# A change to a kernel

A Trainium2 kernel in raw Bass. Each change is traced through the code before it is run; then its result is given, and at the end why.

## The inputs

From the reference program:

~~~python
D_MODEL = 1024
BATCH = 1
SEQ = 512
DEPTH = 1
DEC_BATCH = 8
DEC_SEQ = 4
PAST_LEN = 2048
PAGE_SIZE = 128
HEAD_DIM = 64
ATTN_WIDTH = D_MODEL // 2
ATTN_HEADS = ATTN_WIDTH // HEAD_DIM
SSM_WIDTH = D_MODEL - ATTN_WIDTH
SSM_GROUP_CH = 16
SSM_GROUPS = SSM_WIDTH // SSM_GROUP_CH
SSM_STATE = 64
WINDOWS = (128, 512, 2048)
DILATIONS = (1, 4, 16)
MAX_WINDOW = 2048
N_BUCKETS = 32
MAX_EXACT = 16
BUCKET_MAX_DIST = 2048
N_EXPERT_GROUPS = 4
EXPERTS_PER_GROUP = 4
EXPERT_TOP_K = 2
D_EXPERT = 512
NORM_EPS = 1e-6
DT_MIN = 1e-3
DT_MAX = 1e-1
F32 = jnp.float32
kernel_name = "hymba_dilated_s5_hmoe_step"
~~~

The reference program's inputs, by name, type and shape:

~~~text
x_prompt: float32 [1, 512, 1024]
x_sample: float32 [8, 4, 1024]
c_prompt: float32 [1, 1024]
c_sample: float32 [8, 1024]
cache_k: float32 [1, 8, 2048, 8, 64]
cache_v: float32 [1, 8, 2048, 8, 64]
state_ssm_re: float32 [1, 8, 32, 64]
state_ssm_im: float32 [1, 8, 32, 64]
rel_bias: float32 [32, 8]
ada_w: float32 [1, 1024, 6144]
ada_b: float32 [1, 6144]
norm1_g: float32 [1, 1024]
w_in: float32 [1, 1024, 2048]
ssm_a_re: float32 [1, 32, 64]
ssm_a_im: float32 [1, 32, 64]
ssm_log_dt: float32 [1, 32]
ssm_b_re: float32 [1, 32, 64, 16]
ssm_b_im: float32 [1, 32, 64, 16]
ssm_c_re: float32 [1, 32, 16, 64]
ssm_c_im: float32 [1, 32, 16, 64]
ssm_d: float32 [1, 32, 16]
glu_a: float32 [1, 32, 16, 16]
glu_b: float32 [1, 32, 16, 16]
attn_out_g: float32 [1, 512]
ssm_out_g: float32 [1, 512]
w_out: float32 [1, 1024, 1024]
norm2_g: float32 [1, 1024]
router_g_w: float32 [1, 1024, 4]
router_g_b: float32 [1, 4]
router_e_w: float32 [1, 4, 1024, 4]
router_e_b: float32 [1, 4, 4]
w_gate: float32 [1, 4, 4, 1024, 512]
w_up: float32 [1, 4, 4, 1024, 512]
w_down: float32 [1, 4, 4, 512, 1024]
final_norm_g: float32 [1024]
~~~

## The kernel

This version passes the check below. Parts that the changes do not touch are left out, as marked.

~~~python
from contextlib import ExitStack
import numpy as np
import concourse.bass as bass
from concourse import mybir
F32 = mybir.dt.float32
U32 = mybir.dt.uint32
I32 = mybir.dt.int32
ALU = mybir.AluOpType
ACT = mybir.ActivationFunctionType
AX = mybir.AxisListType
P = 128
D = 1024
KD = D // P
SEQ = 512
NSEQ, TDEC = 8, 4
NS = NSEQ * TDEC
NTOK = SEQ + NS
HALF = NTOK // 2
TW = [P] * (SEQ // P) + [NS]
NT = len(TW)
QT = SEQ // P
HEADS, DH = 8, 64
AW = HEADS * DH
NC = NSEQ + 1
PAST = 2048
WINDOWS, DILATIONS = (128, 512, 2048), (1, 4, 16)
BUCKETS, MAX_EXACT = 32, 16
GRP, GC, ST = 32, 16, 64
STT = GRP * ST // P
# ... lines 30 to 38 left out
CK = len(CROWS)
CB = CK // P
DK = CK + NS
SLOT = 4096
R1 = 4
R2 = 6
N_ADA, N_WIN = 12, 4
IT_ADA, IT_WIN = 0, N_ADA
IT_OH = IT_WIN + N_WIN
# ... lines 48 to 65 left out
def _constants():
# ... lines 67 to 77 left out
    for g in range(2):
        seq = 4 * g + p // 32
        tok = np.arange(NS)
# ... lines 81 to 93 left out
    cols, at = {}, 0
# ... lines 95 to 112 left out
NPAR = _at
# ... lines 114 to 120 left out
def build(nc, I, O):
    ctx = ExitStack()
    with ctx:
        _build(nc, I, O, ctx)
def _build(nc, I, O, ctx):
    B0 = 16512
    def at(name, shape, off, dt=F32):
        assert off % 32 == 0 and B0 + off + 4 * int(np.prod(shape[1:])) <= 229368, name
        return nc.alloc_sbuf_tensor_at(name, shape, dt, offset=B0 + off)
    def sem(name):
        return ctx.enter_context(nc.semaphore(name))
    RING, E, C, SM = 0, 65536, 98304, 98304 + 6656
    HT, QK, V, U = 106496, 123904, 141312, 151552
    TAB, W = 160256, 176640
    ring = [at(f"ring{i}", [P, SLOT], RING + 16384 * i) for i in range(R1)]
    bt = [at("bt_re", [P, STT, P], E), at("bt_im", [P, STT, P], E + 8192)]
    ct = [at("ct_re", [P, STT, 32], E + 16384), at("ct_im", [P, STT, 32], E + 18432)]
    s5_at = [[E + 20480 + 2048 * i for i in range(6)],
             [QK + 2048 * i for i in range(4)] + [V + 2048 * i for i in range(2)]]
    xr, xi, gr, gi, hr, hi = [[at(f"s5_{n}{b}", [P, 4, CH], s5_at[b][i]) for b in range(2)]
                              for i, n in enumerate(("xr", "xi", "gr", "gi", "hr", "hi"))]
    ering = [at(f"ering{i}", [P, SLOT], RING + 16384 * i) for i in range(R2)]
    NCC = CONST.shape[1]
    assert NCC * 4 <= 6656, NCC
    const = at("const", [P, NCC], C)
    def cst(name, rows=P):
        a, b = CCOL[name]
        return const[0:rows, a:b]
    sm_at = [SM]
    def small(name, cols, rows=P, dt=F32):
        t = at(name, [rows, cols], sm_at[0], dt)
        sm_at[0] += (4 * cols + 31) // 32 * 32
        assert sm_at[0] <= HT, name
        return t
    mag, cth, sth = small("mag", 16), small("cth", 16), small("sth", 16)
    ctab33 = small("tab33", 8, BUCKETS + 1)
# ... lines 157 to 159 left out
    ctmp = small("ctmp", 16)
    stat = small("stat", 64)
    dstat = small("dstat", 64)
    rssm = small("rssm", 8)
    nbias = small("nbias", 2 * NS)
# ... lines 165 to 176 stand in the diff
    cosT, sinT = at("cosT", [P, STT, CH], TAB), at("sinT", [P, STT, CH], TAB + 8192)
    xt = at("xt", [P, 2, D], W)
    hb = at("hb", [P, 2, D], W + 8192)
    par = at("par", [P, NPAR], W + 8192)
    bbr, bbi = at("bbr", [P, STT, GC], W + 8192 + 2304), at("bbi", [P, STT, GC], W + 8192 + 3328)
    bt1, bt2 = at("bt1", [P, STT, GC], W + 8192 + 4352), at("bt2", [P, STT, GC], W + 8192 + 5376)
    pr = at("pr", [P, 20, 16], W + 8192 + 6400)
    assert NPAR * 4 <= 2304 and 6400 + 1280 <= 8192
    modP, modS = at("modP", [P, 2, D], W + 16384), at("modS", [NS, 2, D], W + 24576)
    bpad = [at("bpad_re", [P, STT, P], W + 16384), at("bpad_im", [P, STT, P], W + 24576)]
    cT, cE, cS = [at(n, [P, KD, NC], W + 32768 + 288 * i) for i, n in enumerate(("cT", "cE", "cS"))]
# ... lines 188 to 201 left out
    padT = at("padT", [BUCKETS + 1, 4, P], W + 27904)
    x2 = at("x2", [P, NT, D], QK)
    mod3P = at("mod3P", [P, 3, D], QK + 20480)
    mod3S = at("mod3S", [NS, 3, D], TAB)
    xt3 = at("xt3", [P, 2, D], W)
    h2 = at("h2", [P, 2, D], W + 8192)
    pt1, pt2 = at("pt1", [P, 2, D], W + 16384), at("pt2", [P, D], W + 24576)
    rw = at("rw", [P, KD, 20], W + 28672)
    rb = at("rb", [1, 20], W + 29312)
    rt_at = [TAB + 12288]
    def rt(name, shape, dt=F32):
# ... lines 213 to 218 left out
    lg = rt("logits", [P, NT, 20])
    g4a, g4b, g4c = [rt(n, [P, NT, 4]) for n in ("g4a", "g4b", "g4c")]
# ... lines 221 to 248 left out
    fgain = at("fgain", [P, D], QK + 20480)
    yg = at("yg", [P, NT, 2, D], RING)
    fo = at("fo", [P, 2, D], W + 16384)
    ps = nc.alloc_psum_tensor("ps", [P, 8, 512], F32)
    mod_d = nc.dram_tensor("mod_d", [NC, 6 * D], F32).ap()
    g_d = nc.dram_tensor("g_d", [HEADS, 640], F32).ap()
    h2_d = nc.dram_tensor("h2_d", [NTOK, D], F32).ap()
    y_d = nc.dram_tensor("y_d", [NTILE * P, D], F32).ap()
    made = {}
    def s(name):
        if name not in made:
            made[name] = sem("s_" + name)
        return made[name]
    rfull = [sem(f"ring_full{i}") for i in range(R1)]
    efull = [sem(f"ering_full{i}") for i in range(R2)]
    s_x = [sem(f"x_full{i}") for i in range(2)]
    s_modst = [sem(f"mod_stored{i}") for i in range(2)]
# ... lines 266 to 272 left out
    def wait_item(eng, i):
        eng.wait_ge(rfull[i % R1], 16 * (i // R1 + 1))
    def used(eng, i):
        if i < IT_WIN:
            eng.wait_ge(s("ada"), i + 1)
        elif i < IT_OH:
# ... lines 279 to 283 left out
        elif i == IT_OH:
# ... lines 285 to 287 left out
            eng.wait_ge(s("dS") if c < 4 else s("dOp"), 4 * g + c % 4 + 1)
        else:
            eng.wait_ge(s("woS"), NT)
    def tok(j):
        return slice(j * P, j * P + TW[j])
# ... lines 293 to 308 stand in the diff
            r = ring[i % R1]
            if i < IT_WIN:
                c = i - IT_ADA
                dst, src = r[:, :].rearrange("p (k n) -> p k n", k=KD), ada_v[:, :, 512 * c:512 * (c + 1)]
            elif i < IT_OH:
                c = i - IT_WIN
                dst, src = r[:, :].rearrange("p (k n) -> p k n", k=KD), win_v[:, :, 512 * c:512 * (c + 1)]
            elif i == IT_OH:
                dst, src = r[0:BUCKETS + 1, 0:TDEC * DK], I["oh_decode"]
            elif i < IT_WO:
                g, m = divmod(i - IT_KV, 8)
                n = 4 * g + m % 4
                dst, src = r[:, 0:4 * CK], I["cache_v" if m >= 4 else "cache_k"][n]
            else:
                c = i - IT_WO
                dst, src = r[:, :].rearrange("p (k n) -> p k n", k=KD), wo_v[:, :, 512 * c:512 * (c + 1)]
            sp.dma_start(dst, src).then_inc(rfull[i % R1], 16)
        def x_tile(j):
# ... lines 327 to 349 stand in the diff
        sp.wait_ge(s("z"), 24)
        for h in range(HEADS):
            if h == 2:
                item(IT_KV + 2)
                item(IT_KV + 3)
            if h >= 2:
                sp.wait_ge(s("S"), QT * (h - 1))
            sp.dma_start(toep[:, h % 2, :], bass.AP(g_d.tensor, 640 * h, [[1, P], [1, SEQ]]))\
                .then_inc(s_toep[h % 2], 16)
        for i in range(IT_KV + 4, N_ITEMS):
            item(i)
        sp.wait_ge(s("gluo"), QT + 1)
# ... lines 362 to 367 stand in the diff
            sp.dma_start(mod3S[t:NS:TDEC, :, :], mod_d[1:NC, 2 * D:5 * D].rearrange("a (v n) -> a v n", v=3))\
              .then_inc(s("mod3"), 16)
        sp.wait_ge(s("attT"), NT)
        sp.wait_ge(s("ssmst"), 32)
        sp.dma_start(rw[:, :, :], I["router_w"]).then_inc(s("mod3"), 16)
        sp.dma_start(rb[:, :], I["router_b"]).then_inc(s("mod3"), 16)
        for j in range(NT):
            if j >= 2:
                sp.wait_ge(s("x2"), j - 1)
            sp.dma_start(xt3[0:TW[j], j % 2, :], I["x"][tok(j), :]).then_inc(s_x3[j % 2], 16)
        done = (s("egate"), s("eup"), s("ey"))
        def expert(e, u):
            for w, (name, k) in enumerate((("w_gate", KD), ("w_up", KD), ("w_down", FE // P))):
                yield (w, ering[3 * u + w][:, :].rearrange("p (k n) -> p k n", k=k),
                       I[name][bass.ds(e, 1)].rearrange("a (k p) n -> p (a k) n", p=P))
        for u in range(2):
            for w, dst, src in expert(u, u):
# ... lines 385 to 389 left out
                sp.dma_start(dst, src).then_inc(efull[m], 16)
        with sp.Fori(1, NE // 2) as i:
            for u in range(2):
                for w, dst, src in expert(2 * i + u, u):
                    sp.wait_ge(done[w], 2 * i + (u - 1))
                    sp.dma_start(dst, src).then_inc(efull[3 * u + w], 16)
        sp.wait_ge(s("eid"), 1)
        pairs = sp.value_load(npair[0:1, 0:1], min_val=0, max_val=EXTRA // 2)
        with sp.Fori(0, EXTRA // 2) as i:
            with sp.If(pairs > i):
                for u in range(2):
                    e = sp.value_load(eidi[0:1, bass.ds(2 * i + u, 1)], min_val=0, max_val=NE - 1)
                    for w, dst, src in expert(e, u):
                        sp.wait_ge(done[w], 2 * i + (NE + u - 1))
                        sp.dma_start(dst, src).then_inc(efull[3 * u + w], 16)
        sp.wait_ge(s("statest"), 16)
        sp.wait_ge(s("kvst"), 48)
        sp.wait_ge(s("ssmst"), 32)
        for b in range(2):
            sp.wait_ge(s_fst[b], 16 * ((NT - b + 1) // 2))
# ... lines 410 to 439 stand in the diff
        for t in range(TDEC):
            for n in range(4):
                ins = pool.tensor_copy(padT[:, t, 32 * n + t:32 * n + 32:TDEC], ctab33[:, :])
                o(ins)
# ... lines 444 to 447 left out
        for h in range(HEADS):
# ... lines 449 to 456 left out
        pool.dma_start(h0v(gr[0]), I["h0_re"]).then_inc(s("h0"), 16)
        pool.dma_start(h0v(gi[0]), I["h0_im"]).then_inc(s("h0"), 16)
# ... lines 459 to 474 left out
        for n, a in enumerate((hr, hi)):
# ... lines 476 to 478 left out
        pool.wait_ge(s("sq"), NT + 1)
        pool.dma_start(glu[:, 0, :, :], I["glu_a"]).then_inc(s("glul"), 16)
        pool.dma_start(glu[:, 1, :, :], I["glu_b"]).then_inc(s("glul"), 16)
        pool.dma_start(y_d[NE * P:NTILE * P, :], I["zero"].partition_broadcast(EXTRA * P)).then_inc(s("yzero"), 16)
        pool.dma_start(O["ssm_s"], states[:, :]).then_inc(s("statest"), 16)
        pool.wait_ge(s("kvst"), 48)
        for i in range(16):
# ... lines 486 to 488 left out
            cs, sn = cosT[:, tq, :], sinT[:, tq, :]
# ... lines 490 to 513 left out
        for j in range(NT):
            w = TW[j]
# ... lines 516 to 523 left out
            pool.dma_start(h2_d[tok(j), :], h2[0:w, j % 2, :]).then_inc(s_h2st[j % 2], 16)
# ... lines 525 to 543 left out
        for j in range(NT):
            w = TW[j]
# ... lines 546 to 549 left out
        for j in range(NT):
            w = TW[j]
            g2 = mod3P[0:w, 1, :] if j < QT else mod3S[0:w, 0, :]
            pool.wait_ge(s("endld"), 96)
            pool.wait_ge(s("ysum"), j + 1)
            a = yg[0:w, j, 0, :]
            pool.tensor_tensor(a, a, g2, ALU.mult).then_inc(s("ygate"), 1)
    @block.scalar
    def _(act):
# ... lines 559 to 603 stand in the diff
            dst = qkT[:, 4 * kind + c, 0:HALF] if kind < 2 else uT[:, c, 0:HALF]
            f(dst, ps[:, z % 2, 0:HALF], ACT.Copy, scale=DH ** -0.5 if kind == 0 else 1.0).then_inc(s("za"), 1)
        act.wait_ge(s("za"), 12)
        act.wait_ge(s("zd"), 12)
        act.wait_ge(s("ve"), NT)
# ... lines 609 to 611 left out
        for st in range(HEADS * QT):
# ... lines 613 to 618 left out
            f(Sb[:, st % 2, 0:m], ps[:, st % 2, 0:m], ACT.Exp, bias=stat[:, 26 + st % 2:27 + st % 2],
              accum_out=stat[:, 28 + st % 2:29 + st % 2]).then_inc(s("P"), 1)
# ... lines 621 to 623 left out
            f(PTs[:, st % 2, 0:m], ps[:, 2 + st % 2, 0:m], ACT.Copy).then_inc(s("ptr"), 1)
        act.wait_ge(s("att"), HEADS * QT)
        for j in range(QT):
            ins = f((Sb, PTs)[j // 2][:, j % 2, :], att[:, j, :], ACT.Square, accum_out=stat[:, j:j + 1])
        ins.then_inc(s("sq"), 1)
        act.wait_ge(s("rin"), NT + 1)
        f(stat[:, 16:16 + QT], stat[:, 8:8 + QT], ACT.Sqrt).then_inc(s("rt"), 1)
        def gelu_in(n, w):
            act.wait_ge(s("yread"), n + 1)
            f(y2[:, :, 0:w], yd[:, :, 0:w], ACT.Square).then_inc(s("ysq"), 1)
# ... lines 634 to 639 left out
        def dec_exp(g):
            act.wait_ge(s("dSm"), g + 1)
            f(dP[:, :], dP[:, :], ACT.Exp, bias=dstat[:, 4:5], accum_out=dstat[:, 5:6]).then_inc(s("dP"), 1)
# ... lines 643 to 645 left out
            f(dPT[:, 4:7, :], ps[:, 3, 0:3 * P].rearrange("p (a b) -> p a b", a=3), ACT.Copy)
            f(dPT[0:NS, 7, :], ps[0:NS, 3, 3 * P:4 * P], ACT.Copy).then_inc(s("dPta"), 1)
        def wo_a(j):
# ... lines 649 to 652 left out
            f(pt1[0:w, j % 2, :].rearrange("p (a b) -> p a b", a=2), ps[0:w, 0:2, :], ACT.Copy).then_inc(s("woa"), 1)
# ... lines 654 to 665 left out
        f(ps[0:NS, 5, :], att[0:NS, QT, :], ACT.Square, accum_out=stat[0:NS, QT:NT]).then_inc(s("sq"), 1)
        act.wait_ge(s("rin"), NT + 2)
        f(stat[0:NS, 16 + QT:16 + NT], stat[0:NS, 8 + QT:8 + NT], ACT.Sqrt).then_inc(s("rt"), 1)
        gelu_gate(4, CH)
        act.wait_ge(s("ssin"), 1)
        f(dstat[:, 24:24 + NT], dstat[:, 16:16 + NT], ACT.Sqrt).then_inc(s("ssrt"), 1)
        for j in range(NT):
# ... lines 673 to 675 left out
            if j >= 2:
                act.wait_ge(s("hTp"), 2 * (NT + j - 1))
                act.wait_ge(s_h2st[j % 2], 16 * (j // 2))
            f(h2[0:w, j % 2, :], x2[0:w, j, :], ACT.Square,
              accum_out=stat[0:w, j:j + 1]).then_inc(s("sq"), 1)
            act.wait_ge(s("rin"), NT + 3 + j)
            f(stat[0:w, 16 + j:17 + j], stat[0:w, 8 + j:9 + j], ACT.Sqrt).then_inc(s("rt"), 1)
            act.wait_ge(s("hTp"), 2 * (NT + j) + 1)
            f(h2T[:, 0:4, tok(j)], ps[:, 6, 0:4 * w].rearrange("p (a b) -> p a b", a=4), ACT.Copy)\
                .then_inc(s("hTa"), 1)
        act.wait_ge(s("h"), 2 * NT)
        act.wait_ge(s("x2"), NT)
        act.dma_start(mod3P[:, 1, :], mod_d[0:1, 5 * D:6 * D].partition_broadcast(P)).then_inc(s("endld"), 16)
        for t in range(TDEC):
            act.dma_start(mod3S[t:NS:TDEC, 0, :], mod_d[1:NC, 5 * D:6 * D]).then_inc(s("endld"), 16)
        act.dma_start(fgain[:, :], I["final_g"].partition_broadcast(P)).then_inc(s("endld"), 16)
# ... lines 692 to 695 left out
        def rows(t, u):
            act.wait_ge(s("xgp"), t + 1)
            f(xgT[:, u, 0:4, :], ps[:, 4, :].rearrange("p (a b) -> p a b", a=4), ACT.Copy).then_inc(s("xga"), 1)
# ... lines 699 to 701 left out
        def hidden(t, u):
            act.wait_ge(s("aTp"), t + 1)
            f(aT[:, u, :, :], ps[:, u, :].rearrange("p (a b) -> p a b", a=4), ACT.Copy).then_inc(s("aTe"), 1)
        def finish(t, u, dst, waity):
# ... lines 706 to 708 left out
            f(ysb[:, u, 0:512], ps[:, 6, :], ACT.Copy).then_inc(s("eya"), 1)
            act.wait_ge(s("eya"), t + 1)
            act.wait_ge(s("eyd"), t + 1)
            act.dma_start(dst, ysb[:, u, :]).then_inc(s_yst[u], 16)
# ... lines 713 to 723 left out
        with act.Fori(1, NE // 2 - 1) as i:
            for u in (1, 0):
# ... lines 726 to 728 left out
                rows(2 * i + (3 - u), 1 - u)
# ... lines 730 to 738 left out
        with act.Fori(0, EXTRA // 2) as i:
            with act.If(pairs > i):
                rows(2 * i + NE, 0)
                gate(2 * i + NE, 0)
                rows(2 * i + (NE + 1), 1)
# ... lines 744 to 750 left out
        for n in range(NT + 2):
            if n < NT:
                j, w = n, TW[n]
                act.wait_ge(s_yg[j], 32)
                f(yg[0:w, j, 0, :], yg[0:w, j, 0, :], ACT.Copy, scale=w1[0:w, j:j + 1]).then_inc(s("yw"), 1)
# ... lines 756 to 758 left out
            w = TW[j]
            act.wait_ge(s("x3"), j + 1)
            f(ps[0:w, 0:2, :], x2[0:w, j, :].rearrange("p (a b) -> p a b", a=2), ACT.Square,
              accum_out=stat[0:w, j:j + 1]).then_inc(s("sq"), 1)
            act.wait_ge(s("rin"), 2 * NT + 3 + j)
            f(stat[0:w, 16 + j:17 + j], stat[0:w, 8 + j:9 + j], ACT.Sqrt).then_inc(s("rt"), 1)
            act.wait_ge(s("fo"), j + 1)
            act.dma_start(O["y"][tok(j), :], fo[0:w, j % 2, :]).then_inc(s_fst[j % 2], 16)
    @block.vector
    def _(dve):
        o = Order(dve, s("dve_order"))
        v = nc.vector
# ... lines 771 to 777 stand in the diff
        o(ts_(lam_re, pa("a_re"), -1e-4, None, ALU.min))
        dve.wait_ge(s("dt"), 1)
        tt_(q_(2), lam_re, dt, ALU.mult).then_inc(s("magin"), 1)
        o(tt_(q_(3), lam_im, dt, ALU.mult))
        big = float(3 << 22)
        c1 = 6.28125
        o(ts_(q_(7), q_(3), 1.0 / (2 * np.pi), big, ALU.mult, ALU.add))
        o(ts_(q_(7), q_(7), -big, None, ALU.add))
# ... lines 786 to 795 stand in the diff
        o(ts_(cth[:, :], q_(8), -2.0, 1.0, ALU.mult, ALU.add))
        dve.wait_ge(s("mag"), 1)
        o(tt_(q_(9), mag[:, :], cth[:, :], ALU.mult))
        o(tt_(q_(10), mag[:, :], sth[:, :], ALU.mult))
        o(ts_(q_(11), q_(9), -1.0, None, ALU.add))
# ... lines 801 to 803 left out
        o(v.reciprocal(q_(12), q_(12)))
# ... lines 805 to 812 left out
        crb = q_(13).unsqueeze(2).broadcast_to([P, STT, GC])
        cib = q_(14).unsqueeze(2).broadcast_to([P, STT, GC])
# ... lines 815 to 820 left out
        tt_(bbi[:, :, :], bt1[:, :, :], bt2[:, :, :], ALU.add).then_inc(s("bbar"), 1)
        o(v.tensor_copy(gains[:, :], par[:, PC["dskip"][0]:PC["ssmg"][1]]))
        o(ts_(gains[:, 8:12], gains[:, 8:12], 0.25, None, ALU.mult))
        o(ts_(ct[1][:, :, :], ct[1][:, :, :], -1.0, None, ALU.mult))
# ... lines 825 to 830 left out
        while m < CH:
# ... lines 832 to 844 left out
            o(ts_(sm_, s2, 2.0, None, ALU.mult))
            m *= 2
        dve.sem_inc(s("tables"), 1)
        dve.wait_ge(s("gp"), 1)
        v.tensor_copy(gsb[:, :], ps[0:HEADS, 6:8, :].rearrange("p a b -> p (a b)")[:, 0:640]).then_inc(s("gsb"), 1)
        def rstd(j, w, width, n):
            dve.wait_ge(s("sq"), n)
            ts_(stat[0:w, 8 + j:9 + j], stat[0:w, j:j + 1], 1.0 / width, EPS, ALU.mult, ALU.add).then_inc(s("rin"), 1)
            dve.wait_ge(s("rt"), n)
            o(v.reciprocal(stat[0:w, 56 + j:57 + j], stat[0:w, 16 + j:17 + j]))
        dve.wait_ge(s("bpad"), 1)
        for j in range(NT):
            w = TW[j]
            rstd(j, w, D, j + 1)
            dve.wait_ge(s("modld"), 80)
            if j >= 2:
                dve.wait_ge(s("hTp"), 2 * (j - 1))
# ... lines 862 to 868 stand in the diff
        def z_half(z):
            kind, c = divmod(z, 4)
            dve.wait_ge(s("z"), 2 * z + 2)
            dst = qkT[:, 4 * kind + c, HALF:NTOK] if kind < 2 else uT[:, c, HALF:NTOK]
            ts_(dst, ps[:, 6 + z % 2, 0:HALF], DH ** -0.5 if kind == 0 else 1.0, None, ALU.mult).then_inc(s("zd"), 1)
        for z in range(8):
            z_half(z)
        for j in range(NT):
            w = TW[j]
# ... lines 878 to 880 left out
            z_half(z)
        dve.wait_ge(s("dbp"), 1)
        o(v.tensor_copy(dbias[:, :], ps[:, 2:4, :].rearrange("p a b -> p (a b)")[:, 0:DK]))
        for g in range(2):
            o(tt_(nbias[:, NS * g:NS * g + NS], dbias[:, CK:DK], cst("newmask")[:, NS * g:NS * g + NS], ALU.add))
        dve.sem_inc(s("dbias"), 1)
        dve.wait_ge(s("buSp"), 1)
        v.tensor_copy(xr[0][:, :, :].rearrange("p a b -> p (a b)"), ps[:, 5, :])
        v.tensor_copy(xi[0][:, :, :].rearrange("p a b -> p (a b)"), ps[:, 6, :]).then_inc(s("buS"), 1)
        NST = HEADS * QT
        def row_max(st):
            h, qt = divmod(st, QT)
            b, m = st % 2, P * (qt + 1)
            dve.wait_ge(s("S"), st + 1)
            o(v.tensor_reduce(stat[:, 24 + b:25 + b], ps[:, b, 0:m], AX.X, ALU.max))
            ts_(stat[:, 26 + b:27 + b], stat[:, 24 + b:25 + b], -1.0, None, ALU.mult).then_inc(s("sm"), 1)
        def head_out(st):
# ... lines 898 to 900 left out
            v.reciprocal(stat[:, 30 + b:31 + b], stat[:, 28 + b:29 + b]).then_inc(s("rd"), 1)
            dve.wait_ge(s("rd"), st + 1)
            dve.wait_ge(s("pv"), st + 1)
            ts_(att[:, qt, DH * h:DH * (h + 1)], ps[:, 4 + qt, DH * h:DH * (h + 1)], stat[:, 30 + b:31 + b], None,
# ... lines 905 to 910 left out
        def att_out(j):
            w = TW[j]
            bank = 2 + j % 2 if j < QT else 5
            dve.wait_ge(s("attT"), j + 1)
            tt_(mixT[:, 0:4, tok(j)], ps[:, bank, 0:4 * w].rearrange("p (a b) -> p a b", a=4),
                gains[:, 4:8].unsqueeze(2).broadcast_to([P, 4, w]), ALU.mult).then_inc(s("attTe"), 1)
        def turn_in(i):
            q, b = i % 4, i % 2
            cs, sn = cosT[:, 4 * q:4 * q + 4, :], sinT[:, 4 * q:4 * q + 4, :]
# ... lines 920 to 925 left out
            tt_(xr[b][:, :, :], bre, cs, ALU.mult)
            tt_(ta[:, :, :], bim, sn, ALU.mult)
            tt_(xi[b][:, :, :], bim, cs, ALU.mult)
# ... lines 929 to 976 left out
        def dec_softmax(g):
# ... lines 978 to 988 left out
            ts_(dstat[:, 4:5], dstat[:, 2:3], -1.0, None, ALU.mult).then_inc(s("dSm"), 1)
# ... lines 990 to 1001 left out
        dve.wait_ge(s("sq"), NT + 1)
        ts_(stat[:, 8:8 + QT], stat[:, 0:QT], 1.0 / AW, EPS, ALU.mult, ALU.add).then_inc(s("rin"), 1)
        for i in range(16):
# ... lines 1005 to 1018 left out
            if i == 0:
                dve.wait_ge(s("rt"), NT + 1)
                o(v.reciprocal(stat[:, 56:56 + QT], stat[:, 16:16 + QT]))
                for j in range(QT):
                    ts_(att[:, j, :], att[:, j, :], stat[:, 56 + j:57 + j], None, ALU.mult).then_inc(s("attn"), 1)
# ... lines 1024 to 1043 left out
        ts_(att[0:NS, QT, :], att[0:NS, QT, :], stat[0:NS, 56 + QT:57 + QT], None, ALU.mult).then_inc(s("attn"), 1)
# ... lines 1045 to 1048 left out
        ts_(dstat[:, 16:16 + NT], dstat[:, 8:8 + NT], 1.0 / (D - AW), EPS, ALU.mult, ALU.add).then_inc(s("ssin"), 1)
# ... lines 1050 to 1060 left out
        for j in range(NT):
# ... lines 1062 to 1067 left out
            dve.wait_ge(s("hTp"), 2 * (NT + j) + 2)
# ... lines 1069 to 1109 left out
        o(v.tensor_tensor_scan(xb[:, :], cst("ones")[:, 0:NE], nx[:, :], 0.0, ALU.mult, ALU.add))
# ... lines 1111 to 1149 left out
        def rows(t, u):
# ... lines 1151 to 1168 left out
        for t in (1, 2):
            u = t % 2
            hidden(t, u)
            rows(t + 1, 1 - u)
            finish(t - 1, 1 - u, None)
        with dve.Fori(1, NE // 2 - 1) as i:
            for u in (1, 0):
                hidden(2 * i + (2 - u), u)
                rows(2 * i + (3 - u), 1 - u)
# ... lines 1178 to 1183 left out
        with dve.Fori(0, EXTRA // 2) as i:
            with dve.If(pairs > i):
                for u in range(2):
                    rows(2 * i + (NE + u), u)
# ... lines 1188 to 1192 left out
        for n in range(NT + 2):
            if n < NT:
                j, w = n, TW[n]
# ... lines 1196 to 1198 left out
            if 1 <= n <= NT:
                j, w = n - 1, TW[n - 1]
                dve.wait_ge(s("ygate"), j + 1)
                tt_(x2[0:w, j, :], x2[0:w, j, :], yg[0:w, j, 0, :], ALU.add).then_inc(s("x3"), 1)
            if n >= 2:
                j, w = n - 2, TW[n - 2]
                rstd(j, w, D, 2 * NT + 3 + j)
                if j >= 2:
                    dve.wait_ge(s_fst[j % 2], 16 * (j // 2))
                stt(out=fo[0:w, j % 2, :], in0=x2[0:w, j, :], scalar=stat[0:w, 56 + j:57 + j], in1=fgain[0:w, :],
                    op0=ALU.mult, op1=ALU.mult).then_inc(s("fo"), 1)
    @block.tensor
    def _(pe):
        t_ = nc.tensor
        mm = t_.matmul
        ident = cst("ident")
# ... lines 1215 to 1245 stand in the diff
                pe.wait_ge(s("hTa"), j - 1)
                pe.wait_ge(s("hTd"), j - 1)
            for half in range(2):
                for c in range(4):
# ... lines 1250 to 1255 stand in the diff
        pe.wait_ge(s("gsb"), 1)
        pe.wait_ge(s("sq"), NT)
        zi = 0
        for it in range(N_WIN):
            i = IT_WIN + it
            wait_item(pe, i)
            r = ring[i % R1]
            if it == 2:
                for j in range(NT):
                    w = TW[j]
                    if j >= 2:
                        pe.wait_ge(s("ve"), j - 1)
                    for k in range(KD):
                        ins = mm(ps[0:w, 2 + j % 2, :], hT[:, k, tok(j)], r[:, 512 * k:512 * (k + 1)],
                                 start=k == 0, stop=k == KD - 1)
                    ins.then_inc(s("v"), 1)
                continue
            for c in range(4):
# ... lines 1274 to 1276 left out
                for n, out in enumerate((ps[:, zi % 2, 0:HALF], ps[:, 6 + zi % 2, 0:HALF])):
                    cols = slice(HALF * n, HALF * (n + 1))
                    for k in range(KD):
                        ins = mm(out, r[:, 512 * k + P * c:512 * k + P * (c + 1)], hT[:, k, cols],
                                 start=k == 0, stop=k == KD - 1)
                    ins.then_inc(s("z"), 1)
                zi += 1
        wait_item(pe, IT_OH)
        pe.wait_ge(s("padt"), 1)
        pe.wait_ge(s("ve"), NT)
        r = ring[IT_OH % R1]
        for b, (c0, c1) in enumerate(((0, 512), (512, DK))):
            for t in range(TDEC):
                ins = mm(ps[:, 2 + b, 0:c1 - c0], padT[:, t, :], r[0:BUCKETS + 1, DK * t + c0:DK * t + c1],
# ... lines 1291 to 1294 left out
        for n in range(2):
            for t in range(STT):
                ins = mm(ps[:, 5 + n, NS * t:NS * (t + 1)], bt[n][:, t, :], uT[:, t // 4, SEQ:NTOK],
# ... lines 1298 to 1301 left out
        def scores(st):
            h, qt = divmod(st, QT)
            rows = slice(64 * (h % 2), 64 * (h % 2) + 64)
# ... lines 1305 to 1346 left out
        def dec_item(m):
# ... lines 1348 to 1350 left out
            rows = slice(32 * n4, 32 * n4 + 32)
# ... lines 1352 to 1375 left out
        def dec_probs_t(g):
# ... lines 1377 to 1379 left out
            tr(ps[0:NS, 3, 3 * P:4 * P], dP[:, CK:DK]).then_inc(s("dPt"), 1)
# ... lines 1381 to 1412 left out
        for t in range(STT):
            r_, q = t % 4, t // 4
# ... lines 1415 to 1439 left out
        def wo(j, half):
            w = TW[j]
            if j:
                pe.wait_ge((s("woa"), s("wog"))[half], j)
# ... lines 1444 to 1449 left out
            ins.then_inc((s("woA"), s("woS"))[half], 1)
# ... lines 1451 to 1463 left out
        def h2_t(j):
            w = TW[j]
            pe.wait_ge(s("h"), NT + j + 1)
            if j:
                pe.wait_ge(s("hTa"), NT + j)
                pe.wait_ge(s("hTd"), NT + j)
            for half in range(2):
# ... lines 1471 to 1473 left out
                ins.then_inc(s("hTp"), 1)
        def logits(j):
            w = TW[j]
            pe.wait_ge(s("hTa"), NT + j + 1)
# ... lines 1478 to 1584 left out
def kernel(**inputs):
# ... lines 1586 to 1600 left out
    par = [state(x["ssm_a_re"][0]), state(x["ssm_a_im"][0]),
# ... lines 1602 to 1606 left out
    A = {
        "zero": np.zeros(D, np.float32),
        "const": CONST,
        "par": np.concatenate(par, axis=1),
        "cT": c_all.reshape(NC, KD, P).transpose(2, 1, 0),
        "tab33": np.concatenate([x["rel_bias"], np.ones((1, HEADS), np.float32)]),
        "oh_prompt": OH_PROMPT, "oh_decode": OH_DECODE,
        "ct_re": blocks(x["ssm_c_re"][0].transpose(0, 2, 1), 2).transpose(1, 0, 2),
# ... lines 1615 to 1621 stand in the diff
        "cache_k": ck.reshape(NSEQ, CK, 4, P).transpose(0, 3, 2, 1).reshape(NSEQ, P, 4 * CK),
        "cache_v": cv.reshape(NSEQ, CB, P, AW).transpose(0, 2, 1, 3).reshape(NSEQ, P, CB * AW),
        "h0_re": state(x["state_ssm_re"][0].transpose(1, 2, 0)), "h0_im": state(x["state_ssm_im"][0].transpose(1, 2, 0)),
        "router_w": np.concatenate([x["router_g_w"][0], x["router_e_w"][0].transpose(1, 0, 2).reshape(D, NE)], axis=1)
        .reshape(KD, P, NG + NE).transpose(1, 0, 2),
        "router_b": np.concatenate([x["router_g_b"][0], x["router_e_b"][0].reshape(-1)])[None, :],
        "w_gate": x["w_gate"][0].reshape(NE, D, FE), "w_up": x["w_up"][0].reshape(NE, D, FE),
        "w_down": x["w_down"][0].reshape(NE, FE, D),
    }
    A = {k: np.ascontiguousarray(a) for k, a in A.items()}
    I = {k: nc.dram_tensor("in_" + k, a.shape, mybir.dt.from_np(a.dtype), kind="ExternalInput").ap()
         for k, a in A.items()}
    shapes = {"y": (NTOK, D), "kT": (AW, NTOK), "v": (NTOK, AW), "ssm_p": (P, 2, STT), "ssm_s": (P, 2 * STT * NSEQ)}
    O = {k: nc.dram_tensor("out_" + k, shp, F32, kind="ExternalOutput").ap() for k, shp in shapes.items()}
    build(nc, I, O)
    r = run_bass_kernel_spmd(nc, [{"in_" + k: a for k, a in A.items()}], core_ids=[0]).results[0]
    y, kT, v, sp, ss = (np.asarray(r["out_" + k]) for k in ("y", "kT", "v", "ssm_p", "ssm_s"))
    k = kT.T
    heads = lambda a, lead: np.ascontiguousarray(a.reshape(lead + (HEADS, DH)))
    sp = sp.transpose(1, 2, 0).reshape(2, 1, 1, GRP, ST)
    ss = ss.reshape(P, 2, STT, NSEQ).transpose(1, 3, 2, 0).reshape(2, 1, NSEQ, GRP, ST)
    c = np.ascontiguousarray
    return (c(y[:SEQ].reshape(1, SEQ, D)), c(y[SEQ:].reshape(NSEQ, TDEC, D)),
# ... lines 1645 to 1647 left out
~~~

## The check

Each version is built for the chip and then run in the instruction-level simulator with its race detector on. The run must end, and the outputs must be finite and agree with the reference within bounds. A version can fail by a data race, a semaphore race, a deadlock, NaN or inf, wrong values, a read of memory that it has not written, or a refusal by the build. The simulator fills memory that was never written with NaN and refuses most reads of bytes that still belong to an earlier tile. The race detector takes semaphore waits and drains, with what follows from them, as order. Queue order serves between TensorE's matmuls and transposes, except in the row-tile case below; on another engine it does not order a compute instruction's write after an earlier compute instruction's read, whatever the distance. It also counts as data races, when nothing orders them, two engines on one PSUM bank and 32-partition quadrant, reads included; two matmuls from different row tiles of one tiling mode into one bank and quadrant; and two Pool instructions in which different Q7 cores both read or both write the same 16 partitions, the cores being counted from each operand's start partition. A wait on an engine's compute instruction covers its earlier compute instructions. Most reads of SBUF or PSUM bytes last written under another tensor's name are refused, padding included.

## Change 1, to the kernel above

~~~diff
--- before.py
+++ after.py
@@ -165,12 +165,12 @@
     hT = at("hT", [P, KD, NTOK], HT)
     mixT = at("mixT", [P, KD, NTOK], HT)
     h2T = at("h2T", [P, KD, NTOK], HT)
-    modsb = at("modsb", [NC, 2, 512], HT)
-    ohp = at("oh_prompt", [BUCKETS + 1, 640], HT + 4096)
-    gsb = at("gsb", [HEADS, 640], HT + 8192)
+    modsb = at("modsb", [NC, 2, 512], E + 20480)
+    ohp = at("oh_prompt", [BUCKETS + 1, 640], E + 24576)
+    gsb = at("gsb", [HEADS, 640], E + 27136)
     toep = at("toeplitz", [P, 2, SEQ], HT)
     qkT = at("qkT", [P, 8, NTOK], QK)
-    adab = at("adab", [1, 6 * D], QK)
+    adab = at("adab", [NC, 6 * D], QK)
     vrow = at("vrow", [P, NT, AW], V)
     uT = at("uT", [P, 4, NTOK], U)
     ngain = at("ngain", [NC, 2, D], U)
@@ -293,16 +293,18 @@
     block = ctx.enter_context(nc.Block())
     @block.sync
     def _(sp):
-        for dst, srcd in ((const[:, :], I["const"]), (par[:, :], I["par"]), (cT[:, :, :], I["cT"]),
+        ada_v = I["ada_w"].rearrange("(k p) n -> p k n", p=P)
+        win_v = I["w_in"].rearrange("(k p) n -> p k n", p=P)
+        wo_v = I["w_out"].rearrange("(k p) n -> p k n", p=P)
+        sp.dma_start(cT[:, :, :], I["cT"]).then_inc(s("cld"), 16)
+        sp.dma_start(ring[0][:, :].rearrange("p (k n) -> p k n", k=KD), ada_v[:, :, 0:512]).then_inc(rfull[0], 16)
+        for dst, srcd in ((par[:, :], I["par"]), (const[:, :], I["const"]),
                           (ctab33[:, :], I["tab33"]), (ohp[:, :], I["oh_prompt"]),
                           (ct[0][:, :, :], I["ct_re"]), (ct[1][:, :, :], I["ct_im"]),
-                          (adab[:, :], I["ada_b"]),
+                          (adab[:, :], I["ada_b"].partition_broadcast(NC)),
                           (ngain[:, 0, :], I["norm1_g"].partition_broadcast(NC)),
                           (ngain[:, 1, :], I["norm2_g"].partition_broadcast(NC))):
             sp.dma_start(dst, srcd).then_inc(s("init"), 16)
-        ada_v = I["ada_w"].rearrange("(k p) n -> p k n", p=P)
-        win_v = I["w_in"].rearrange("(k p) n -> p k n", p=P)
-        wo_v = I["w_out"].rearrange("(k p) n -> p k n", p=P)
         def item(i):
             if i >= R1:
                 used(sp, i - R1)
@@ -327,23 +329,25 @@
             if j >= 2:
                 sp.wait_ge(s("h"), j - 1)
             sp.dma_start(xt[0:TW[j], j % 2, :], I["x"][tok(j), :]).then_inc(s_x[j % 2], 16)
-        for i in range(8):
+        for i in range(1, 8):
             item(i)
         sp.wait_ge(s("tables"), 1)
         for j in range(2):
             x_tile(j)
-        for i in range(8, IT_OH):
-            item(i)
         for b in range(2):
-            sp.wait_ge(s_modst[b], 16 * N_ADA // 2)
+            sp.wait_ge(s_modst[b], 32)
         sp.wait_ge(s("btT"), 8)
         sp.dma_start(modP[:, :, :], mod_d[0:1, 0:2 * D].rearrange("a (v n) -> (a v) n", v=2)
                      .partition_broadcast(P)).then_inc(s("modld"), 16)
         for t in range(TDEC):
             sp.dma_start(modS[t:NS:TDEC, :, :], mod_d[1:NC, 0:2 * D].rearrange("a (v n) -> a v n", v=2))\
               .then_inc(s("modld"), 16)
+        item(8)
         for j in range(2, NT):
+            item(7 + j)
             x_tile(j)
+        for i in range(7 + NT, IT_OH):
+            item(i)
         for i in range(IT_OH, IT_KV + 2):
             item(i)
         sp.wait_ge(s("gst"), 16)
@@ -362,6 +366,8 @@
         sp.wait_ge(s("dOp"), NSEQ)
         sp.wait_ge(s("attS"), 1)
         sp.wait_ge(s("kvst"), 48)
+        for b in range(2):
+            sp.wait_ge(s_modst[b], 16 * N_ADA // 2)
         sp.dma_start(mod3P[:, :, :], mod_d[0:1, 2 * D:5 * D].rearrange("a (v n) -> (a v) n", v=3)
                      .partition_broadcast(P)).then_inc(s("mod3"), 16)
         for t in range(TDEC):
@@ -410,30 +416,36 @@
     @block.gpsimd
     def _(pool):
         o = Order(pool, s("pool_order"))
-        pool.wait_ge(s("init"), 160)
         for b in range(2):
             o(pool.memset(bpad[b][:, :, :], 0.0))
+        pool.wait_ge(s("init"), 144)
+        def mod_chunk(c):
+            pool.wait_ge(s("adae"), c + 1)
+            m = modsb[:, c % 2, :]
+            ins = pool.tensor_tensor(m, m, adab[:, 512 * c:512 * (c + 1)], ALU.add)
+            if c in (2, 3, 8, 9):
+                o(ins)
+                ins = pool.tensor_tensor(m, m, ngain[:, c // 6, 512 * (c % 2):512 * (c % 2) + 512], ALU.mult)
+            ins.then_inc(s("modg"), 1)
+        pool.wait_ge(s("bbar"), 1)
         for half in range(2):
             for r in range(4):
                 for b, src in enumerate((bbr, bbi)):
-                    if half == 0 and r == 0 and b == 0:
-                        pool.wait_ge(s("bbar"), 1)
                     rows = slice(64 * half, 64 * half + 64)
                     c0 = 32 * r + GC * half
-                    ins = pool.tensor_copy(bpad[b][rows, r::4, c0:c0 + GC], src[rows, r::4, :])
-                    o(ins)
+                    o(pool.tensor_copy(bpad[b][rows, r::4, c0:c0 + GC], src[rows, r::4, :]))
         pool.sem_inc(s("bpad"), 1)
-        for n, c in enumerate((2, 3, 8, 9)):
-            pool.wait_ge(s("adae"), c + 1)
-            m = modsb[:, c % 2, :]
-            gn = ngain[:, c // 6, 512 * (c % 2):512 * (c % 2) + 512]
-            pool.tensor_tensor(m, m, gn, ALU.mult).then_inc(s("modg"), 1)
+        for c in range(5):
+            mod_chunk(c)
         pool.wait_ge(s("modld"), 80)
         for j in range(NT):
             w = TW[j]
             pool.wait_ge(s("hA"), j + 1)
             sh = modP[:, 0, :] if j < QT else modS[:, 0, :]
             pool.tensor_tensor(hb[0:w, j % 2, :], hb[0:w, j % 2, :], sh, ALU.add).then_inc(s("h"), 1)
+            mod_chunk(5 + j)
+        for c in range(5 + NT, N_ADA):
+            mod_chunk(c)
         pool.wait_ge(s("hTp"), 2 * NT)
         pool.wait_ge(s("h"), NT)
         o(pool.memset(padT[:, :, :], 0.0))
@@ -559,45 +571,48 @@
         o = Order(act, s("act_order"))
         def f(out, in_, func, **kw):
             return nc.scalar.activation(out, in_, func, **kw)
-        act.wait_ge(s("init"), 160)
+        act.wait_ge(s("cld"), 16)
         f(cE[:, :, :], cT[:, :, :], ACT.Exp, scale=-1.0).then_inc(s("cexp"), 1)
+        act.wait_ge(s("init"), 144)
         f(pr[:, 1, :], par[:, PC["log_dt"][0]:PC["log_dt"][1]], ACT.Exp).then_inc(s("dt"), 1)
         act.wait_ge(s("magin"), 1)
         f(mag[:, :], pr[:, 2, :], ACT.Exp).then_inc(s("mag"), 1)
         act.wait_ge(s("phr"), 1)
         f(pr[:, 5, :], pr[:, 4, :], ACT.Sin).then_inc(s("sin"), 1)
         f(pr[:, 6, :], pr[:, 4, :], ACT.Sin, scale=0.5).then_inc(s("sin"), 1)
-        for c in range(N_ADA):
+        def mod_chunk(c):
             act.wait_ge(s("ada"), c + 1)
             if c >= 2:
                 act.wait_ge(s_modst[c % 2], 16 * (c // 2))
-            scale_row = c in (2, 3, 8, 9)
-            f(modsb[:, c % 2, :], ps[0:NC, c % 2, :], ACT.Copy, bias=1.0 if scale_row else 0.0)\
+            f(modsb[:, c % 2, :], ps[0:NC, c % 2, :], ACT.Copy, bias=1.0 if c in (2, 3, 8, 9) else 0.0)\
                 .then_inc(s("adae"), 1)
-            if scale_row:
-                act.wait_ge(s("modg"), {2: 1, 3: 2, 8: 3, 9: 4}[c])
-            else:
-                act.wait_ge(s("adae"), c + 1)
+            act.wait_ge(s("modg"), c + 1)
             act.dma_start(mod_d[:, 512 * c:512 * (c + 1)], modsb[:, c % 2, :]).then_inc(s_modst[c % 2], 16)
-            if c == 3:
-                for n in range(8):
-                    act.wait_ge(s("btT"), n + 1)
-                    b, q = n // 4, n % 4
-                    f(bt[b][:, 4 * q:4 * q + 4, :], ps[:, 2 + n % 2, :].rearrange("p (a b) -> p a b", a=4), ACT.Copy)\
-                        .then_inc(s("btTe"), 1)
+        for c in range(4):
+            mod_chunk(c)
+        for n in range(8):
+            act.wait_ge(s("btT"), n + 1)
+            b, q = n // 4, n % 4
+            f(bt[b][:, 4 * q:4 * q + 4, :], ps[:, 2 + n % 2, :].rearrange("p (a b) -> p a b", a=4), ACT.Copy)\
+                .then_inc(s("btTe"), 1)
         act.wait_ge(s("gsb"), 1)
         act.dma_start(g_d, gsb[:, :]).then_inc(s("gst"), 16)
-        for j in range(NT):
-            w = TW[j]
-            act.wait_ge(s_x[j % 2], 16 * (j // 2 + 1))
-            f(ps[0:w, 6:8, :], xt[0:w, j % 2, :].rearrange("p (a b) -> p a b", a=2), ACT.Square,
-              accum_out=stat[0:w, j:j + 1]).then_inc(s("sq"), 1)
-            act.wait_ge(s("rin"), j + 1)
-            f(stat[0:w, 16 + j:17 + j], stat[0:w, 8 + j:9 + j], ACT.Sqrt).then_inc(s("rt"), 1)
-            act.wait_ge(s("hTp"), 2 * j + 1)
-            act.wait_ge(s("gst"), 16)
-            f(hT[:, 0:4, tok(j)], ps[:, 2 + 2 * (j % 2), 0:4 * w].rearrange("p (a b) -> p a b", a=4), ACT.Copy)\
-                .then_inc(s("hTa"), 1)
+        for c in range(4, N_ADA):
+            j = c - 4
+            if j < NT:
+                w = TW[j]
+                act.wait_ge(s_x[j % 2], 16 * (j // 2 + 1))
+                f(ps[0:w, 6:8, :], xt[0:w, j % 2, :].rearrange("p (a b) -> p a b", a=2), ACT.Square,
+                  accum_out=stat[0:w, j:j + 1]).then_inc(s("sq"), 1)
+                act.wait_ge(s("rin"), j + 1)
+                f(stat[0:w, 16 + j:17 + j], stat[0:w, 8 + j:9 + j], ACT.Sqrt).then_inc(s("rt"), 1)
+            mod_chunk(c)
+            j = c - 5
+            if 0 <= j < NT:
+                w = TW[j]
+                act.wait_ge(s("hTp"), 2 * j + 1)
+                f(hT[:, 0:4, tok(j)], ps[:, 2 + 2 * (j % 2), 0:4 * w].rearrange("p (a b) -> p a b", a=4), ACT.Copy)\
+                    .then_inc(s("hTa"), 1)
         for z in range(12):
             kind, c = divmod(z, 4)
             act.wait_ge(s("z"), 2 * z + 1)
@@ -771,7 +786,11 @@
         tt_, ts_, stt = v.tensor_tensor, v.tensor_scalar, v.scalar_tensor_tensor
         o(v.memset(stat[:, :], 1.0))
         o(v.memset(dstat[:, :], 1.0))
-        dve.wait_ge(s("init"), 160)
+        dve.wait_ge(s("cexp"), 1)
+        o(ts_(cE[:, :, :], cE[:, :, :], 1.0, None, ALU.add))
+        o(v.reciprocal(cE[:, :, :], cE[:, :, :]))
+        tt_(cS[:, :, :], cT[:, :, :], cE[:, :, :], ALU.mult).then_inc(s("cs"), 1)
+        dve.wait_ge(s("init"), 144)
         pa = lambda n: par[:, PC[n][0]:PC[n][1]]
         q_ = lambda i: pr[:, i, :]
         lam_re, lam_im, dt = q_(0), pa("a_im"), q_(1)
@@ -786,10 +805,6 @@
         o(stt(out=q_(4), in0=q_(7), scalar=-c1, in1=q_(3), op0=ALU.mult, op1=ALU.add))
         o(stt(out=q_(4), in0=q_(7), scalar=-(2 * np.pi - c1), in1=q_(4), op0=ALU.mult, op1=ALU.add))
         ts_(q_(4), q_(4), 3.1415925, -3.1415925, ALU.min, ALU.max).then_inc(s("phr"), 1)
-        dve.wait_ge(s("cexp"), 1)
-        o(ts_(cE[:, :, :], cE[:, :, :], 1.0, None, ALU.add))
-        o(v.reciprocal(cE[:, :, :], cE[:, :, :]))
-        tt_(cS[:, :, :], cT[:, :, :], cE[:, :, :], ALU.mult).then_inc(s("cs"), 1)
         dve.wait_ge(s("sin"), 2)
         o(v.tensor_copy(sth[:, :], q_(5)))
         o(tt_(q_(8), q_(6), q_(6), ALU.mult))
@@ -862,7 +877,6 @@
             A = modP[:, 1, :] if j < QT else modS[:, 1, :]
             stt(out=hb[0:w, j % 2, :], in0=xt[0:w, j % 2, :], scalar=stat[0:w, 56 + j:57 + j], in1=A,
                 op0=ALU.mult, op1=ALU.mult).then_inc(s("hA"), 1)
-            dve.wait_ge(s("gst"), 16)
             dve.wait_ge(s("hTp"), 2 * j + 2)
             v.tensor_copy(hT[:, 4:8, tok(j)], ps[:, 3 + 2 * (j % 2), 0:4 * w].rearrange("p (a b) -> p a b", a=4))\
                 .then_inc(s("hTd"), 1)
@@ -1215,31 +1229,15 @@
         def tr(out, in_):
             n = in_.shape[0]
             return mm(out, lhsT=in_, rhs=ident[0:n, 0:n], start=True, stop=True, is_transpose=True)
-        pe.wait_ge(s("init"), 160)
-        mm(ps[0:HEADS, 6, :], ctab33[:, :], ohp[:, 0:512], start=True, stop=True)
-        mm(ps[0:HEADS, 7, 0:128], ctab33[:, :], ohp[:, 512:640], start=True, stop=True).then_inc(s("gp"), 1)
-        pe.wait_ge(s("cs"), 1)
-        for c in range(N_ADA):
+        def ada(c):
             if c >= 2:
                 pe.wait_ge(s("adae"), c - 1)
-            out = ps[0:NC, c % 2, :]
-            mm(out, cst("ones", 1)[:, 0:NC], adab[:, 512 * c:512 * (c + 1)], start=True, stop=False)
             wait_item(pe, IT_ADA + c)
             r = ring[(IT_ADA + c) % R1]
             for k in range(KD):
-                ins = mm(out, cS[:, k, :], r[:, 512 * k:512 * (k + 1)], start=False, stop=k == KD - 1)
+                ins = mm(ps[0:NC, c % 2, :], cS[:, k, :], r[:, 512 * k:512 * (k + 1)], start=k == 0, stop=k == KD - 1)
             ins.then_inc(s("ada"), 1)
-            if c == 3:
-                pe.wait_ge(s("bpad"), 1)
-                for n in range(8):
-                    b, q = n // 4, n % 4
-                    if n >= 2:
-                        pe.wait_ge(s("btTe"), n - 1)
-                    for r_ in range(4):
-                        ins = tr(ps[:, 2 + n % 2, P * r_:P * (r_ + 1)], bpad[b][:, 4 * q + r_, :])
-                    ins.then_inc(s("btT"), 1)
-        pe.wait_ge(s("btTe"), 8)
-        for j in range(NT):
+        def h_t(j):
             w = TW[j]
             pe.wait_ge(s("h"), j + 1)
             if j >= 2:
@@ -1250,6 +1248,29 @@
                     k = 4 * half + c
                     ins = tr(ps[:, 2 + 2 * (j % 2) + half, w * c:w * (c + 1)], hb[0:w, j % 2, P * k:P * (k + 1)])
                 ins.then_inc(s("hTp"), 1)
+        pe.wait_ge(s("cs"), 1)
+        ada(0)
+        ada(1)
+        pe.wait_ge(s("init"), 144)
+        mm(ps[0:HEADS, 6, :], ctab33[:, :], ohp[:, 0:512], start=True, stop=True)
+        mm(ps[0:HEADS, 7, 0:128], ctab33[:, :], ohp[:, 512:640], start=True, stop=True).then_inc(s("gp"), 1)
+        ada(2)
+        ada(3)
+        pe.wait_ge(s("bpad"), 1)
+        for n in range(8):
+            b, q = n // 4, n % 4
+            if n >= 2:
+                pe.wait_ge(s("btTe"), n - 1)
+            for r_ in range(4):
+                ins = tr(ps[:, 2 + n % 2, P * r_:P * (r_ + 1)], bpad[b][:, 4 * q + r_, :])
+            ins.then_inc(s("btT"), 1)
+        ada(4)
+        pe.wait_ge(s("btTe"), 8)
+        for j in range(NT):
+            ada(5 + j)
+            h_t(j)
+        for c in range(5 + NT, N_ADA):
+            ada(c)
         pe.wait_ge(s("hTa"), NT)
         pe.wait_ge(s("hTd"), NT)
         pe.wait_ge(s("adae"), N_ADA)
@@ -1615,7 +1636,7 @@
         "ct_im": blocks(x["ssm_c_im"][0].transpose(0, 2, 1), 2).transpose(1, 0, 2),
         "glu_a": blocks(x["glu_a"][0], 8).transpose(1, 0, 2),
         "glu_b": blocks(x["glu_b"][0], 8).transpose(1, 0, 2),
-        "ada_w": x["ada_w"][0], "ada_b": x["ada_b"],
+        "ada_w": x["ada_w"][0], "ada_b": x["ada_b"][0],
         "norm1_g": x["norm1_g"][0], "norm2_g": x["norm2_g"][0], "final_g": x["final_norm_g"],
         "w_in": x["w_in"][0], "w_out": x["w_out"][0],
         "x": np.concatenate([x["x_prompt"][0], x["x_sample"].reshape(NS, D)]),
~~~

### Trace

1. Diff, in order.
 - `modsb`, `ohp` and `gsb` move from HT to E+20480, E+24576 and E+27136, and `adab` grows to nine rows.
 - SP loads `cT` on the new `cld` and ring item 0 first. `init` now has nine loads, with `adab` broadcast.
 - SP waits `s_modst` at 32 before the modP/modS load, interleaves items 8 to 11 with x tiles, and waits for 96 only before mod3P.
 - Pool waits `init` at 144, and `mod_chunk` adds the bias and multiplies four chunks by the gain, raising `modg` on each.
 - ACT gets `mod_chunk`, with chunks 4 to 11 mixed with the norm tiles.
 - DVE computes `cS` first and loses its `gst` wait.
 - PE drops the bias matmul and spreads `ada(c)` among the transposes in banks 2 to 5.
 - The host passes `ada_b[0]`.

2. Do the counts and first inputs agree? The list holds par, const, tab33, ohp, two ct, adab and two ngain: 9*16=144. ACT waits `cld` 16 before reading `cT`. DVE waits `cexp`, which carries that load, and PE waits `cs`. Item 0 raises `rfull[0]` to 16 and `range(1, 8)` continues with item 1. Item 4 waits `ada` 1 before overwriting ring[0]. The counts agree.

3. Is the arithmetic kept? Before, a scale row was (1 + cW + b)*g. Now ACT writes cW + 1.0, Pool adds b and, behind `o(ins)`, multiplies by g. Chunk 2 takes ngain row 0 columns 0:512, chunk 9 takes row 1 columns 512:1024. All operands are SBUF, which Pool may use, and all start at partition 0. The bias is 6*1024 values broadcast to nine rows. PE starts at k==0, which replaces the removed starting matmul. Values hold.

4. Does the interleave block?
 - First trip: PE runs `ada(4)`. SP item 8 waits `ada` 5. ACT at c=4 squares tile 0, gets `rin` 1, and copies chunk 4. Pool gives `modg` 5, then takes `hA` 1, raises `h` to 1 and enters chunk 5. PE has issued `ada(5)` after `adae` 4, then `h_t(0)`. ACT c=5 gets x tile 1, and DVE reaches it after `hTp` 2.
 - Middle, c=8: x tile 4 needs `h` 3 and item 11, which needs `ada` 8. `ada(7)` precedes `h_t(2)`, so both arrive. PE `ada(8)` needs `adae` 7 and ring item 8. `h_t(3)` needs `hTa` 2, given at c=6.
 - Last: `ada(9)` needs `adae` 8. `h_t(4)` needs `hTa` 3, given at c=7. Chunks 10 and 11 drain one by one: item 12 waits `ada` 9 and nothing PE needs for chunk 11 sits behind it.
 No cycle is found.

5. Is `s_modst` unambiguous? ACT waits 16*(c//2) before chunk c, so each semaphore has one store outstanding. SP at 32 on both means chunks 0 to 3 landed, which are columns 0:2048, exactly modP and modS.

6. PSUM: `ada(c)` uses bank c%2 after `adae` c-1, and ACT reads it after `ada`. ACT's Square writes banks 6:8 only after `gsb`, which covers the `gp` matmuls and the DVE read. Transposes use 2 to 5 after `btTe` 8. z matmuls enter bank 0 after `adae` 12. No bank overlap arises.

7. Does the wider `adab` meet later data? QK+24576=148480, below U=151552. It covers qkT and most of vrow. Pool's last read is chunk 11, bytes 146432 to 148480, inside vrow. ACT's first qkT write follows `modg` 12. PE's z start follows `adae` 12, which is raised before Pool reads chunk 11. DVE's first qkT write ends at byte 141312, and chunks up to 10 were read before `adae` 12, because ACT waited `modg` 11 first. The vrow write comes after z 0 to 7; the PE bank waits between (lines 1274 to 1276) are left out, though bank 0 reuse has to follow `za`. This one closes only as far as those lines show.

8. What else lives at E+20480? `s5_at[0]` is E+20480+2048*i, so `xr[0]` is E+20480 to 22528, `xi[0]` the next 2048, then `gr[0]`, `gi[0]`, `hr[0]`, `hi[0]`. modsb slot 0 is exactly `xr[0]`'s bytes, slot 1 exactly `xi[0]`'s, on partitions 0 to 8. `ohp` equals `gr[0]` and the first 512 bytes of `gi[0]`, and `gsb` runs over `gi[0]` and `hr[0]`.
 - `ohp` is read by PE before `gp`. Pool waits `hTp` 10 before the h0 load, which covers it.
 - `gsb` is read by the `g_d` store until `gst` 16. SP waits that before the toep loads. Pool's lines 449 to 456, ahead of the h0 loads, are left out.

9. Are the modsb stores finished before DVE writes there? DVE runs
 `dve.wait_ge(s("buSp"), 1)`
 `v.tensor_copy(xr[0]..., ps[:, 5, :])` and the `xi[0]` copy.
 The readers are `act.dma_start(mod_d[...], modsb[:, c % 2, :]).then_inc(s_modst[c % 2], 16)`. For c=10, ACT waits `s_modst[0]` 80, and for c=11 `s_modst[1]` 80, which cover chunks 8 and 9. The stores of chunks 10 and 11 bring them to 96. The Trainium skill's DMA page says only the full completion increment shows the transfer finished, and completion is not FIFO per issuing engine.

10. Who waits for 96? The old code had SP wait 96 before `modld`, so DVE's `modld` 80 carried it. Now `modld` carries only 32. The 96 wait stands after `dOp` NSEQ and `attS` 1, feeding `mod3`, far behind `buS`. DVE's route to `buSp` is `z`, `v`, `dbp`, then the bu matmuls. PE waits there on `adae` 12, `hTa`, `hTd`, `gsb`, `sq`, ring items and `padt`. `adae` 12 precedes even the issue of store 11. `za` may give ACT's issue of it, never its completion. `gst` is a different semaphore. SP's items up to IT_KV+1 follow ring uses and earlier waits such as `s_modst` 32, none of them for 96. Lines 1291 to 1301 are left out, but nothing printed carries 96 to DVE, and the diff adds no such wait elsewhere.

11. Weighing. Deadlock, counts and values hold. The foremost finding is DVE's overwrite of `xr[0]` and `xi[0]` against DMA reads of modsb for chunks 10 and 11. The stores would probably have ended long before, so values would survive, yet no wait orders them. A detector that takes only waits and drains as order should report it. The forecast is a data race.

Verdict before the run: it fails with a data race (chance of passing: 14 in 100).

### Result

The version failed with a data race.

~~~text
RaceCondition: Single-core race (core 0)
WRITE(s5_xr0_57) without proper synchronization with prior op READ(modsb_93) that updates mod_stored0 to 96, but this WRITE only waited on mod_stored0 >= 80. The prior op is SDMA packets on HWDGE queue of Activation (qActDynamicHW) engines 0,1,2,3,4,5,6,7,8 (#11 on engine 0).
Prior Instruction I-1294 : ACT DMACopy wait:S[s_modg]>=11 out=[dt.float32@mod_d_set+5120:[[6144, 9], [1, 512]]] in=[dt.float32@modsb_93_set:[[1024, 9], [1, 512]]] queue=qActDynamicHW mode=Copy oob_is_err=True cce_op=AluOpType.bypass single_packet=False ant_dge_precooked=True  update:S[mod_stored0]+=16
Current Instruction I-2213 : DVE TensorCopy wait:S[s_buSp]>=1 out=[dt.float32@s5_xr0_57_set:[[512, 128], [1, 512]]] in=[dt.float32@ps_set+2560:[[4096, 128], [1, 512]]] 
~~~

## Trying a fix

Steps 9 to 11 found this: `mod_stored0` 80 is ACT's wait before chunk 10's store, I-1294 raises it to 96, and I-2213 writes `xr[0]`. DVE needs 96 on both semaphores. Pool's `gi[0]` load gets the explicit `gst` wait that step 8 left to unprinted lines.

~~~diff
--- before.py
+++ after.py
@@ -467,4 +467,5 @@
         h0v = lambda a: flat(a)[:, 0:STT * NSEQ].rearrange("p (s n) -> p s n", s=STT)
         tmpv = lambda i: flat(ta)[:, 128 * i:128 * i + 128].rearrange("p (s n) -> p s n", s=STT)
+        pool.wait_ge(s("gst"), 16)
         pool.dma_start(h0v(gr[0]), I["h0_re"]).then_inc(s("h0"), 16)
         pool.dma_start(h0v(gi[0]), I["h0_im"]).then_inc(s("h0"), 16)
@@ -900,4 +901,6 @@
         dve.sem_inc(s("dbias"), 1)
         dve.wait_ge(s("buSp"), 1)
+        for b in range(2):
+            dve.wait_ge(s_modst[b], 16 * N_ADA // 2)
         v.tensor_copy(xr[0][:, :, :].rearrange("p a b -> p (a b)"), ps[:, 5, :])
         v.tensor_copy(xi[0][:, :, :].rearrange("p a b -> p (a b)"), ps[:, 6, :]).then_inc(s("buS"), 1)
~~~

Six stores per slot reach exactly 96, so both DVE copies now follow every read of `modsb`. ACT issues stores 10 and 11 without needing `buS`, and `gst` is raised before the norm tiles, so neither wait should close a cycle. The remaining risk is a second overlap in left-out lines, chiefly around `gi[0]`, `hr[0]` or the wider `adab`; the printed waits make that less likely than a pass. Chance of passing: 83 in 100.

The patched version passed the check.

The run confirms that the patched version passes the check; it was not run on a chip. The two waits for 96 cure the fault and give up only DVE's freedom to start its copies before the last `mod_d` stores land. The message names no race at the `gst` wait, and the run does not show whether it was needed. The forecast's "`gst` is raised before the norm tiles" is false: ACT only issues that store before them.

## Why change 1 failed

The check takes semaphore waits and drains, with what follows from them, as order, and the Trainium skill's DMA page gives the deciding rule: only the full completion increment shows that a transfer is finished. Before the change, SP's wait for 96 stood ahead of the `modld` loads that DVE waits for, and `modsb` lay at HT, off these bytes. A chip has the same hazard: a late store would put S5 data into `mod_d`, though the long gap makes that unlikely; not run.

The trace in hindsight. The forecast made before the first run was right, by the real cause. Steps 8 to 10 decided it: exact overlap, last waits of 80, and no printed path carrying 96 to DVE. The message confirms the `xr[0]` pair. For `xi[0]` the race stays likely; the patched version waits for both.

Step 7 has a false number: "DVE's first qkT write ends at byte 141312". With `HALF` = 272 that write covers QK+1088 to QK+2176 and ends at 126080; 141312 is the end of all of `qkT`. Its conclusion for that write stands.

Step 7 rested on left-out lines 1274 to 1276, step 8 on 449 to 456, and step 10 on 1291 to 1301. For the semaphore of chunk 10, the message settles step 10's doubt: those lines carried no wait for 96 to DVE.

To carry over. When a staging buffer of a DMA store moves onto bytes reused later, or an early full-count wait is lowered, find for each later occupant's first write the path that carries the last store's full semaphore count, here 96 and not 80.
